# A change to a kernel

A Trainium2 kernel in Tile. Each change is traced through the code before it is run; then its result is given, and at the end why.

## The inputs

From the reference program:

~~~python
D_MODEL = 1024
BATCH = 1
SEQ = 128
DEPTH = 4
DEC_BATCH = 1
DEC_SEQ = 256
PAST_LEN = 128
GRID_W = 64
N_MIXERS = 3
N_MLA = (DEPTH + 2) // 3
N_HGRN = (DEPTH + 1) // 3
N_SWA = DEPTH // 3
MLA_HEADS = 8
MLA_Q_LORA = 512
MLA_KV_LORA = 256
MLA_NOPE_DIM = 128
MLA_ROPE_DIM = 64
MLA_V_DIM = 128
MLA_SCALE = (MLA_NOPE_DIM + MLA_ROPE_DIM) ** -0.5
HG_HEADS = 8
HG_DK = D_MODEL // HG_HEADS
HG_DV = D_MODEL // HG_HEADS
HG_CHUNK = 32
SWA_HEADS = 16
SWA_KV_HEADS = 4
SWA_GROUP = SWA_HEADS // SWA_KV_HEADS
SWA_HEAD_DIM = 64
SWA_WINDOW = 128
SWA_BLOCK = 128
SWA_SCALE = SWA_HEAD_DIM ** -0.5
D_FF = -(-8 * D_MODEL // (3 * 256)) * 256
Q_BLOCK = 128
ROPE_BASE = 10000.0
NORM_EPS = 1e-6
NEG_INF = -1e30
kernel_name = 'hybrid_dit_mla_hgrn2_swa_step'
F32 = jnp.float32
~~~

The reference program's inputs, by name, type and shape:

~~~text
x_prompt: float32 [1, 128, 1024]
x_sample: float32 [1, 256, 1024]
cache_mla_ckv: float32 [1, 2, 128, 256]
cache_mla_krope: float32 [1, 2, 128, 64]
state_hgrn: float32 [1, 1, 2, 8, 128, 128]
cache_swa_k: float32 [1, 1, 128, 4, 64]
cache_swa_v: float32 [1, 1, 128, 4, 64]
c: float32 [1, 1024]
c_ctx: float32 [1024]
ada_w: float32 [4, 1024, 6144]
ada_b: float32 [4, 6144]
norm_mix: float32 [4, 1024]
norm_ffn: float32 [4, 1024]
ffn_w_gate: float32 [4, 1024, 2816]
ffn_w_up: float32 [4, 1024, 2816]
ffn_w_down: float32 [4, 2816, 1024]
final_norm: float32 [1024]
mla_w_dq: float32 [2, 1024, 512]
mla_q_norm: float32 [2, 512]
mla_w_uq: float32 [2, 512, 1536]
mla_w_dkv: float32 [2, 1024, 320]
mla_kv_norm: float32 [2, 256]
mla_w_uk: float32 [2, 256, 1024]
mla_w_uv: float32 [2, 256, 1024]
mla_w_o: float32 [2, 1024, 1024]
hg_w_q: float32 [1, 1024, 1024]
hg_w_f: float32 [1, 2, 1024, 1024]
hg_w_i: float32 [1, 1024, 1024]
hg_w_g: float32 [1, 1024, 1024]
hg_o_norm: float32 [1, 128]
hg_w_o: float32 [1, 1024, 1024]
hg_lb_logits: float32 [2, 4, 1024]
swa_w_q: float32 [1, 1024, 1024]
swa_w_k: float32 [1, 1024, 256]
swa_w_v: float32 [1, 1024, 256]
swa_w_o: float32 [1, 1024, 1024]
swa_sink: float32 [1, 16]
~~~

## The kernel

This version passes the check below. Parts that the changes do not touch are left out, as marked.

~~~python
from contextlib import ExitStack, nullcontext
import ml_dtypes
import numpy as np
import concourse.bacc as _bacc
import concourse.bass as bass
import concourse.tile as tile
from concourse import mybir
from concourse.bass_utils import run_bass_kernel_spmd
F32 = mybir.dt.float32
F32R = mybir.dt.float32r
BF16 = mybir.dt.bfloat16
I32 = mybir.dt.int32
AF = mybir.ActivationFunctionType
ALU = mybir.AluOpType
AX = mybir.AxisListType
PSUM = bass.MemoryType.PSUM
P = 128
D = 1024
KD = 8
T = 384
TB = 386
NC = 128
DEPTH = 4
NFF = 22
EPS = 1e-6
GRID_W = 64
MLA_SCALE = 192 ** -0.5
SWA_SCALE = 64 ** -0.5
GROUPS = ((0, 0, NC), (1, NC, T))
SWAP16 = list(range(16, 32)) + list(range(16))
FEED = 0.5
WB = 3
RB = 4
AB = 3
LAG = 2
C_GAIN = 0
C_QN = 72
C_KVN = 80
C_ON = 84
C_SINK = 85
C_LB = 101
C_ADAB = 165
C_CC = 357
C_N = 373
def build(nc, tc, ia, oa, layers=range(DEPTH)):
    with ExitStack() as top:
        _build(nc, tc, ia, oa, layers, top)
def _build(nc, tc, ia, oa, layers, top):
    V, S, G, TE, SP = nc.vector, nc.scalar, nc.gpsimd, nc.tensor, nc.sync
    const = top.enter_context(tc.tile_pool(name="const", bufs=1))
    wp = top.enter_context(tc.tile_pool(name="wp", bufs=1))
    hp = top.enter_context(tc.tile_pool(name="hp", bufs=1))
    tp = top.enter_context(tc.tile_pool(name="tp", bufs=2))
    pacc = top.enter_context(tc.tile_pool(name="pacc", bufs=2, space=PSUM))
    patt = top.enter_context(tc.tile_pool(name="patt", bufs=3, space=PSUM))
    pmis = top.enter_context(tc.tile_pool(name="pmis", bufs=1, space=PSUM))
    def acc():
        return pacc.tile([P, 512], F32, tag="acc", name="acc")
    def scp():
        return patt.tile([P, 512], F32, tag="sc", name="scps")
    def ttp():
        return patt.tile([P, 512], F32, tag="tt", name="ttps", bufs=2)
    def misp():
        return pmis.tile([P, 512], F32, tag="mis", name="misps")
    rot = [0]
    def acc6():
        rot[0] += 1
        return (acc, scp)[rot[0] % 2]()
    cst = const.tile([P, C_N], F32, name="cst")
    SP.dma_start(out=cst, in_=ia["cst"])
    xT = const.tile([P, KD, T], F32, name="xT")
    idsel = const.tile([P, 134], F32, name="idsel")
    ident, sel4, sel2 = idsel[:, 0:128], idsel[:, 128:132], idsel[:, 132:134]
    gains = cst[:, C_GAIN:C_QN].rearrange("p (a k) -> p a k", k=8)
    epst = const.tile([P, 1], F32, name="epst")
    V.memset(epst, EPS)
    ones = {}
    for n in (1024, 512, 256, 128):
        ones[n] = const.tile([P, P], F32, name=f"ones{n}")
        G.memset(ones[n], 1.0 / n)
    cond = const.tile([P, 8, 32], F32, name="cond")
    V.memset(cond, 0.0)
    last_silu = [S.activation(out=cond[:, :, 0:2], in_=cst[:, C_CC:C_CC + 16].rearrange("p (k v) -> p k v", v=2),
                              func=AF.Silu)]
    cbc = const.tile([P, 2, 1024], F32, name="cbc")
    def ln_exp():
        with tc.issue_after(last_silu[0].ins):
            S.preload_act_table_set("natural_log_exp_and_others")
# ... lines 89 to 93 left out
    def wsplit(src, cols, keep=False):
        raw = wp.tile([P, 1024], F32, tag="raw", name="raw", bufs=RB)
        d = SP.dma_start(out=raw[:, :cols], in_=src)
        hi = wp.tile([P, 1024], F32R, tag="whi", name="whi", bufs=WB)
        lo = wp.tile([P, 1024], F32R, tag="wlo", name="wlo", bufs=WB)
        a = S.activation(out=hi[:, :cols], in_=raw[:, :cols], func=AF.Copy)
        b = V.tensor_tensor(out=lo[:, :cols], in0=raw[:, :cols], in1=hi[:, :cols].bitcast(F32), op=ALU.subtract)
        ada_tick(d.ins, a.ins, b.ins)
        return (hi, lo, raw) if keep else (hi, lo)
    def mm3(out, ah, al, bh, bl, start, stop):
        TE.matmul(out, lhsT=ah, rhs=bh, start=start, stop=False)
        TE.matmul(out, lhsT=ah, rhs=bl, start=False, stop=False)
        TE.matmul(out, lhsT=al, rhs=bh, start=False, stop=stop)
    def gemm(ps, w, n, xh, xl, k0=0, off=0, start=True, stop=True):
        hi, lo = w
        for k in range(n):
            c = slice(off + k * 128, off + (k + 1) * 128)
            mm3(ps, hi[:, c], lo[:, c], xh[:, k0 + k], xl[:, k0 + k],
                start and k == 0, stop and k == n - 1)
    def rstd_of(sumsq, n, r):
# ... lines 114 to 116 left out
        y = tp.tile([P, T], F32, tag="rsy", name="rsy", bufs=1)
        t = tp.tile([P, T], F32, tag="rst", name="rst", bufs=1)
        S.activation(out=r, in_=ps, func=AF.Ln, bias=epst)
        S.activation(out=y, in_=r, func=AF.Exp, scale=-0.5)
        V.tensor_tensor(out=t, in0=y, in1=y, op=ALU.mult)
        V.scalar_tensor_tensor(out=t, in0=ps, scalar=EPS, in1=t, op0=ALU.add, op1=ALU.mult)
        V.tensor_scalar(out=t, in0=t, scalar1=-0.5, scalar2=1.5, op0=ALU.mult, op1=ALU.add)
        V.tensor_tensor(out=r, in0=y, in1=t, op=ALU.mult)
        return r
    class SumSq:
        def __init__(self, tag, count, split=False):
            self.t = tp.tile([P, T], F32, tag="ss" + tag, name="ss" + tag, bufs=1)
            self.n = 0
            self.count = count
            self.split = split
            self.parts = [self.t]
        def add(self, src, bias=None):
            q = self.t if self.n == 0 else tp.tile([P, T], F32, tag="sq", name="sq")
            if bias is None:
                S.activation(out=q, in_=src, func=AF.Square)
            else:
                for v, c0, c1 in GROUPS:
                    S.activation(out=q[:, c0:c1], in_=src[:, c0:c1], func=AF.Square, bias=bias[:, v:v + 1])
            self.n += 1
            if self.n == self.count and self.split:
                self.parts.append(q)
            elif self.n > 1:
                V.tensor_tensor(out=self.t, in0=self.t, in1=q, op=ALU.add)
    mods = {}
    def mod_of(L):
        if L not in mods:
            mods[L] = const.tile([P, 6, 8, 2], F32, tag="mod", name="mod", bufs=2)
        return mods[L]
    def ada_pe(L, seg, tag, bufs, x_at=()):
        mod = mod_of(L)
        ps = ttp()
        for k in range(8):
# ... lines 154 to 156 left out
            raw = wp.tile([P, 1024], F32, tag=tag, name="araw", bufs=bufs)
# ... lines 158 to 162 left out
        sb = wp.tile([P, 1024], F32, tag=tag, name="adasb", bufs=bufs)[:, 0:512]
        S.activation(out=sb, in_=ps, func=AF.Copy)
# ... lines 165 to 169 left out
        bias = cst[:, b0:b0 + 8].rearrange("p (c j) -> p c j", j=4).unsqueeze(3).to_broadcast([P, 2, 4, 2])
        V.tensor_tensor(out=mod[:, seg].rearrange("p (c j) v -> p c j v", j=4), in0=src, in1=bias, op=ALU.add)
    def ada_pair(L, g, tag, bufs):
        mod = mod_of(L)
        ps = ttp()
        for k in range(8):
            for hf in range(2):
                raw = wp.tile([P, 1024], F32, tag=tag, name="araw", bufs=bufs)
# ... lines 178 to 184 left out
        sb = wp.tile([P, 1024], F32, tag=tag, name="adasb", bufs=bufs)[:, 0:512]
        S.activation(out=sb, in_=ps, func=AF.Copy)
# ... lines 187 to 190 left out
        dst = mod[:, 2 * g:2 * g + 2].rearrange("p s (c j) v -> p (s c) j v", j=4)
        b0 = C_ADAB + L * 48 + g * 16
        bias = cst[:, b0:b0 + 16].rearrange("p (c j) -> p c j", j=4).unsqueeze(3).to_broadcast([P, 4, 4, 2])
        V.tensor_tensor(out=dst, in0=src, in1=bias, op=ALU.add)
    prods, sums = [], []
    def ada_start(d):
        L, seg, k = feed.pop(0)
        raw = wp.tile([P, 1024], F32, tag="araw", name="araw", bufs=AB)
        with tc.issue_after(d) if d else nullcontext():
            SP.dma_start(out=raw, in_=ia["adaT"][L, seg * 8 + k])
        pr = wp.tile([P, 1024], F32, tag="apr", name="apr", bufs=1)
        G.tensor_tensor(out=pr, in0=raw, in1=cbc[:, 0], op=ALU.mult)
        G.tensor_tensor(out=raw, in0=raw, in1=cbc[:, 1], op=ALU.mult)
        prods.append([LAG, L, seg, k, (pr, raw)])
    def ada_sum(a):
        _, L, seg, k, pr = prods.pop(0)
        with tc.issue_after(a) if a else nullcontext():
            for v in range(2):
                S.activation(out=pr[v], in_=pr[v], func=AF.Copy, accum_out=mod_of(L)[:, seg, k, v:v + 1])
        if k == 7:
            sums.append([1, L, seg])
    def ada_bias(b):
        _, L, seg = sums.pop(0)
        b0 = C_ADAB + L * 48 + seg * 8
        mod = mods[L]
        with tc.issue_after(b) if b else nullcontext():
            V.tensor_tensor(out=mod[:, seg], in0=mod[:, seg],
                            in1=cst[:, b0:b0 + 8].unsqueeze(2).to_broadcast([P, 8, 2]), op=ALU.add)
    def ada_tick(d, a, b):
        while sums and sums[0][0] <= 0:
            ada_bias(b)
        while prods and prods[0][0] <= 0:
            ada_sum(a)
        for q in prods + sums:
            q[0] -= 1
        credit[0] += credit[1]
        while credit[0] >= 1.0 and feed:
            credit[0] -= 1.0
            ada_start(d)
    def ada_jobs(L, segs):
        feed.extend((L, seg, k) for seg in segs for k in range(8))
    def need(L, *segs):
        def late(q, o):
            return any(x[o] == L and x[o + 1] in segs for x in q)
        while late(feed, 0):
            ada_start(None)
        while late(prods, 1):
            ada_sum(None)
        while late(sums, 1):
            ada_bias(None)
    class Norm:
        def __init__(self, L, which):
            need(L, 3 * which + 1)
            self.L, self.which = L, which
            mod = mods[L]
            self.A = tp.tile([P, 8, 2], F32, tag="modA", name="modA")
            gi = L if which == 0 else 4 + L
            V.scalar_tensor_tensor(out=self.A, in0=mod[:, 3 * which + 1], scalar=1.0,
                                   in1=gains[:, gi].unsqueeze(2).to_broadcast([P, 8, 2]),
                                   op0=ALU.add, op1=ALU.mult)
            self.hh = hp.tile([P, KD, TB], F32R, tag="hh", name="hh")
            self.hl = hp.tile([P, KD, TB], F32R, tag="hl", name="hl")
            self.ss = SumSq("x", KD)
        def shift(self):
            need(self.L, 3 * self.which)
            B = mods[self.L][:, 3 * self.which]
            S.activation(out=self.hh[:, :, T:TB], in_=B, func=AF.Copy)
            V.tensor_tensor(out=self.hl[:, :, T:TB], in0=B, in1=self.hh[:, :, T:TB].bitcast(F32), op=ALU.subtract)
        def chunk(self, k):
            self.ss.add(xT[:, k])
            for v, c0, c1 in GROUPS:
                a = self.A[:, k, v:v + 1]
                S.activation(out=self.hh[:, k, c0:c1], in_=xT[:, k, c0:c1], func=AF.Copy, scale=a)
                V.scalar_tensor_tensor(out=self.hl[:, k, c0:c1], in0=xT[:, k, c0:c1], scalar=a,
                                       in1=self.hh[:, k, c0:c1].bitcast(F32), op0=ALU.mult, op1=ALU.subtract)
        def done(self):
            self.r = rstd_of(self.ss.parts, 1024, tp.tile([P, T], F32, tag="rh", name="rh", bufs=1))
        def proj(self, src, pool):
            if early:
                return early.pop(0)
            w = wsplit(src, 1024)
            ps = pool()
            gemm(ps[:, :TB], w, 8, self.hh, self.hl)
            b = tp.tile([P, 2], F32, tag="hb", name="hb", bufs=8)
            V.tensor_copy(out=b, in_=ps[:, T:TB])
            return self.scaled(ps), b
        def scaled(self, ps):
            t = tp.tile([P, T], F32, tag="ev", name="ev", bufs=3)
            V.tensor_tensor(out=t, in0=ps[:, :T], in1=self.r, op=ALU.mult)
            return t
    class Final:
        def __init__(self):
            self.ss = SumSq("x", KD, True)
        def shift(self):
            pass
        def chunk(self, k):
            self.ss.add(xT[:, k])
            S.activation(out=xT[:, k], in_=xT[:, k], func=AF.Copy, scale=gains[:, 8, k:k + 1])
        def done(self):
            self.r = rstd_of(self.ss.parts, 1024, tp.tile([P, T], F32, tag="rh", name="rh", bufs=1))
    def residual(L, which, m, ps, nxt):
        for v, c0, c1 in GROUPS:
            V.scalar_tensor_tensor(out=xT[:, m, c0:c1], in0=ps[:, c0:c1],
                                   scalar=mods[L][:, 3 * which + 2, m, v:v + 1],
                                   in1=xT[:, m, c0:c1], op0=ALU.mult, op1=ALU.add)
        nxt.chunk(m)
    def proj_out(L, src, oh, ol):
        while extra:
            extra.pop(0)()
        need(L, 2)
        nxt = Norm(L, 1)
        nxt.shift()
        for m in range(8):
            w = wsplit(src[m], 1024)
            ps = acc()
            gemm(ps[:, :T], w, 8, oh, ol)
            residual(L, 0, m, ps, nxt)
        nxt.done()
        return nxt
    def addb(eng, out, t, b, rows=slice(0, P), cols=(0, T)):
        for v, c0, c1 in GROUPS:
            c0, c1 = max(c0, cols[0]), min(c1, cols[1])
            if c0 >= c1:
                continue
            o = out[:, c0 - cols[0]:c1 - cols[0]]
            if eng is S:
                S.activation(out=o, in_=t[rows, c0:c1], func=AF.Identity, bias=b[rows, v:v + 1])
            else:
                eng.tensor_scalar(out=o, in0=t[rows, c0:c1], scalar1=b[rows, v:v + 1], scalar2=None, op0=ALU.add)
    def ohl():
        return (hp.tile([P, KD, T], F32R, tag="bh", name="oh"), hp.tile([P, KD, T], F32R, tag="bl", name="ol"))
    def to_tokens(dst, t, pool):
        ps = pool()
        for i in range(3):
            TE.transpose(ps[:, i * 128:(i + 1) * 128], t[:, i * 128:(i + 1) * 128], ident)
        S.activation(out=dst, in_=ps[:, :T].rearrange("p (t c) -> p t c", t=3), func=AF.Copy)
    def load_tab(pool):
        tab = pool.tile([P, 2, 256], F32, name="tab")
        SP.dma_start(out=tab, in_=ia["tab"][:, 0:512].rearrange("p (a t) -> p a t", a=2))
        return tab
    def rope(tab, dst, z, tmp_pool):
        sh = tmp_pool.tile([P, 256], F32, tag="rsh", name="rsh", bufs=1)
        V.stream_shuffle(out=sh, in_=z, mask=SWAP16)
        t1 = tmp_pool.tile([P, 256], F32, tag="rt1", name="rt1", bufs=1)
        G.tensor_tensor(out=t1, in0=z, in1=tab[:, 0], op=ALU.mult)
        V.tensor_tensor(out=sh, in0=sh, in1=tab[:, 1], op=ALU.mult)
        for d, rows in dst:
            V.tensor_tensor(out=d, in0=t1[rows], in1=sh[rows], op=ALU.add)
    def softmax_pt(pool, psA, psB, scale, sink, ptb):
        m3 = pool.tile([P, 3], F32, tag="m3", name="m3")
        V.tensor_reduce(out=m3[:, 0:1], in_=psA[:, 0:128], axis=AX.X, op=ALU.max)
        V.tensor_reduce(out=m3[:, 1:2], in_=psA[:, 128:512], axis=AX.X, op=ALU.max)
        V.tensor_reduce(out=m3[:, 2:3], in_=psB[:, 0:384], axis=AX.X, op=ALU.max)
        nm = pool.tile([P, 3], F32, tag="nm", name="nm")
        if sink is None:
            V.tensor_scalar(out=nm, in0=m3, scalar1=-scale, scalar2=None, op0=ALU.mult)
        else:
            V.tensor_scalar(out=nm, in0=m3, scalar1=-scale, scalar2=sink[1], op0=ALU.mult, op1=ALU.min)
        pr = pool.tile([P, 896], F32, tag="pr", name="pr")
        s3 = pool.tile([P, 3], F32, tag="s3", name="s3")
        for i, (src, c0, c1) in enumerate(((psA[:, 0:128], 0, 128), (psA[:, 128:512], 128, 512),
                                           (psB[:, 0:384], 512, 896))):
            S.activation(out=pr[:, c0:c1], in_=src, func=AF.Exp, scale=scale, bias=nm[:, i:i + 1],
                         accum_out=s3[:, i:i + 1])
        if sink is not None:
            es = pool.tile([P, 3], F32, tag="es", name="es")
            S.activation(out=es, in_=nm, func=AF.Exp, bias=sink[0])
            V.tensor_tensor(out=s3, in0=s3, in1=es, op=ALU.add)
        r3 = pool.tile([P, 3], F32, tag="r3", name="r3")
        V.reciprocal(out=r3, in_=s3)
        for i, (c0, c1) in enumerate(((0, 128), (128, 512), (512, 896))):
            V.tensor_scalar(out=pr[:, c0:c1], in0=pr[:, c0:c1], scalar1=r3[:, i:i + 1], scalar2=None,
                            op0=ALU.mult)
        pt = pool.tile([P, 896], F32, tag="pt", name="pt", bufs=ptb)
        order = [0, 1, 4, 2, 5, 3, 6]
        t1 = ttp()
        for i, b in enumerate(order[:4]):
            TE.transpose(t1[:, i * 128:(i + 1) * 128], pr[:, b * 128:(b + 1) * 128], ident)
        S.activation(out=pt[:, 0:512], in_=t1, func=AF.Copy)
        t2 = ttp()
        for i, b in enumerate(order[4:]):
            TE.transpose(t2[:, i * 128:(i + 1) * 128], pr[:, b * 128:(b + 1) * 128], ident)
        V.tensor_copy(out=pt[:, 512:896], in_=t2[:, 0:384])
        return pt
    def pv(out, v, c0, c1, pt, **kw):
        TE.matmul(out[:, 0:128], lhsT=v[:, 0, c0:c1], rhs=pt[:, 0:128], start=True, stop=True, **kw)
        for j in range(3):
            TE.matmul(out[:, 128:384], lhsT=v[:, 1 + j, c0:c1], rhs=pt[:, 128 + 256 * j:384 + 256 * j],
                      start=j == 0, stop=j == 2, **kw)
    def mla(L, j, H):
        with ExitStack() as es:
            p1 = es.enter_context(tc.tile_pool(name="mla1", bufs=1))
            p2 = es.enter_context(tc.tile_pool(name="mla2", bufs=2))
            tab = load_tab(p1)
            ckv = p1.tile([P, 2, 512], F32, name="ckv")
            SP.dma_start(out=ckv[:, :, 384:512], in_=ia["cckv"][j])
            kr = [p1.tile([P, 512], F32, name=f"kr{e}") for e in range(2)]
# ... lines 388 to 391 left out
            for b in range(2):
                t, hb = H.proj(ia["dkv"][j, b], acc6)
                kss.add(t, hb)
                c = C_KVN + 2 * j + b
                for v, c0, c1 in GROUPS:
                    V.tensor_scalar(out=ckv[:, b, c0:c1], in0=t[:, c0:c1], scalar1=hb[:, v:v + 1],
                                    scalar2=cst[:, c:c + 1], op0=ALU.add, op1=ALU.mult)
            rk = rstd_of(kss.parts, 256, p1.tile([P, T], F32, tag="rq", name="rk"))
            ch = p1.tile([P, 2, 512], F32R, name="ch")
            cl = p1.tile([P, 2, 512], F32R, name="cl")
# ... lines 402 to 405 left out
            SP.dma_start(out=oa["o_ckv"][j], in_=ckv[:, :, 0:NC])
            t, hb = H.proj(ia["dkv"][j, 2], acc6)
            for e in range(2):
                rows = slice(64 * e, 64 * e + 64)
                addb(S, kr[e][rows], t, hb, rows, (0, NC))
            z = p2.tile([P, 256], F32, tag="z", name="z")
            addb(S, z, t, hb, cols=(NC, T))
            rope(tab, [(kr[e][64 * e:64 * e + 64, NC:T], slice(64 * e, 64 * e + 64)) for e in range(2)], z, p2)
            SP.dma_start(out=oa["o_krope"][j], in_=kr[0][0:64, 0:NC])
            qss = SumSq("m", 4)
            qh = p1.tile([P, 4, T], F32R, name="qh")
            ql = p1.tile([P, 4, T], F32R, name="ql")
            for b in range(4):
                t, hb = H.proj(ia["dq"][j, b], acc6)
                qss.add(t, hb)
                c = C_QN + 4 * j + b
                for v, c0, c1 in GROUPS:
                    V.tensor_scalar(out=t[:, c0:c1], in0=t[:, c0:c1], scalar1=hb[:, v:v + 1],
                                    scalar2=cst[:, c:c + 1], op0=ALU.add, op1=ALU.mult)
                S.activation(out=qh[:, b], in_=t, func=AF.Copy)
                V.tensor_tensor(out=ql[:, b], in0=t, in1=qh[:, b].bitcast(F32), op=ALU.subtract)
            rq = rstd_of(qss.parts, 512, p1.tile([P, T], F32, tag="rq", name="rq"))
            oh, ol = ohl()
            vh = [hp.tile([P, 4, 512], F32, tag=n, name="v") for n in ("hh", "hl")]
            uqw = {}
            for hpair in range(4):
                if extra:
                    extra.pop(0)()
                if hpair % 2 == 0:
                    hf = hpair // 2
                    wh, wl = wsplit(ia["uv"][j, hf], 1024)
                    for t in range(4):
                        ps = acc()
                        for k in range(2):
                            c = slice(k * 512, (k + 1) * 512)
# ... lines 441 to 447 left out
                for b in range(3):
                    gb = 3 * hpair + b
                    if gb % 2 == 0:
                        uqw = wsplit(ia["uq"][j, gb // 2], 1024)
                    ps = acc()
                    gemm(ps[:, :T], uqw, 4, qh, ql, off=(gb % 2) * 512)
                    qt = p2.tile([P, T], F32, tag="qn", name="qn", bufs=5)
                    if b < 2:
                        V.tensor_tensor(out=qt, in0=ps[:, :T], in1=rq, op=ALU.mult)
                    else:
                        V.tensor_tensor(out=qt[:, :NC], in0=ps[:, :NC], in1=rq[:, :NC], op=ALU.mult)
                        z = p2.tile([P, 256], F32, tag="z", name="z")
                        V.tensor_tensor(out=z, in0=ps[:, NC:T], in1=rq[:, NC:T], op=ALU.mult)
                        rope(tab, [(qt[:, NC:T], slice(0, P))], z, p2)
                    qn.append(qt)
                for e in range(2):
                    h = 2 * hpair + e
                    ps = acc()
                    off = (h % 4) * 256
                    gemm(ps, ukw, 2, ch, cl, off=off)
                    kn = p2.tile([P, 512], F32, tag="kn", name="kn")
                    S.activation(out=kn, in_=ps, func=AF.Copy)
                    psA, psB = scp(), scp()
                    for out, qs, ks in ((psA[:, 0:128], 0, slice(0, 128)), (psA[:, 128:512], 1, slice(128, 512)),
# ... lines 472 to 474 left out
                        TE.matmul(out, lhsT=qn[2][:, qc], rhs=kr[e][:, ks], start=False, stop=True)
                    pt = softmax_pt(p2, psA, psB, MLA_SCALE, None, 1)
                    po = misp()
                    pv(po, vh[h // 4], h % 4 * 128, (h % 4 + 1) * 128, pt)
# ... lines 479 to 481 left out
    def swa(L, H):
        with ExitStack() as es:
            p1 = es.enter_context(tc.tile_pool(name="swa1", bufs=1))
            p2 = es.enter_context(tc.tile_pool(name="swa2", bufs=2))
            tab = load_tab(p1)
            bm = p1.tile([P, 384], BF16, name="bm")
            SP.dma_start(out=bm, in_=ia["bm"])
            nsink = p1.tile([P, 16], F32, name="nsink")
            V.tensor_scalar(out=nsink, in0=cst[:, C_SINK:C_SINK + 16], scalar1=-1.0, scalar2=None, op0=ALU.mult)
            kz = [[p1.tile([P, 512], F32, name=f"kz{b}{e}") for e in range(2)] for b in range(2)]
            v = p1.tile([P, 4, 256], F32, name="sv")
            SP.dma_start(out=v[:, 3], in_=ia["cv"])
            for b in range(2):
                t, hb = H.proj(ia["sk"][b], acc6)
                for e in range(2):
                    rows = slice(64 * e, 64 * e + 64)
                    V.memset(kz[b][e][64 * (1 - e):64 * (1 - e) + 64, :], 0.0)
                    SP.dma_start(out=kz[b][e][rows, 384:512], in_=ia["ck"][b, rows])
                    addb(S, kz[b][e][rows], t, hb, rows, (0, NC))
                z = p2.tile([P, 256], F32, tag="z", name="z")
                addb(S, z, t, hb, cols=(NC, T))
                rope(tab, [(kz[b][e][64 * e:64 * e + 64, NC:T], slice(64 * e, 64 * e + 64)) for e in range(2)], z, p2)
                for e in range(2):
                    rows = slice(64 * e, 64 * e + 64)
                    SP.dma_start(out=oa["o_sk"][b, rows], in_=kz[b][e][rows, 0:NC])
            for b in range(2):
                t, hb = H.proj(ia["sv"][b], acc6)
                addb(V, t, t, hb)
                to_tokens(v[:, 0:3, b * 128:(b + 1) * 128], t, acc6)
            SP.dma_start(out=oa["o_sv"], in_=v[:, 0])
            oh, ol = ohl()
            for blk in range(8):
                b = blk // 4
                t, hb = H.proj(ia["sq"][blk], acc)
                qt = p2.tile([P, T], F32, tag="qt", name="qt")
                addb(S, qt, t, hb, cols=(0, NC))
                z = p2.tile([P, 256], F32, tag="z", name="z")
                addb(S, z, t, hb, cols=(NC, T))
                rope(tab, [(qt[:, NC:T], slice(0, P))], z, p2)
                pts = []
                for e in range(2):
# ... lines 523 to 530 left out
                    sk = (cst[:, C_SINK + si:C_SINK + si + 1], nsink[:, si:si + 1])
                    pts.append(softmax_pt(p2, psA, psB, SWA_SCALE, sk, 2))
                po = misp()
                for e in range(2):
# ... lines 535 to 539 left out
    def lower_bounds(p1):
        lg = cst[:, C_LB:C_LB + 64].rearrange("p (d a h) -> p d a h", d=2, a=4)
        mx = p1.tile([P, 2, 8], F32, name="lbmx")
        V.tensor_tensor(out=mx, in0=lg[:, :, 0], in1=lg[:, :, 1], op=ALU.max)
        for a in (2, 3):
            V.tensor_tensor(out=mx, in0=mx, in1=lg[:, :, a], op=ALU.max)
        e = p1.tile([P, 2, 4, 8], F32, name="lbe")
        V.tensor_tensor(out=e, in0=lg, in1=mx.unsqueeze(2).to_broadcast([P, 2, 4, 8]), op=ALU.subtract)
        S.activation(out=e, in_=e, func=AF.Exp)
        sm = p1.tile([P, 2, 8], F32, name="lbs")
        V.tensor_tensor(out=sm, in0=e[:, :, 0], in1=e[:, :, 1], op=ALU.add)
        for a in (2, 3):
            V.tensor_tensor(out=sm, in0=sm, in1=e[:, :, a], op=ALU.add)
        V.reciprocal(out=sm, in_=sm)
        p0 = p1.tile([P, 2, 8], F32, name="lbp0")
        V.tensor_tensor(out=p0, in0=e[:, :, 0], in1=sm, op=ALU.mult)
        lb = p1.tile([P, 2, 8], F32, name="lb")
        V.tensor_tensor(out=lb, in0=e[:, :, 1], in1=sm, op=ALU.mult)
        V.tensor_tensor(out=lb, in0=lb, in1=p0, op=ALU.add)
        V.tensor_tensor(out=lb, in0=lb, in1=p0, op=ALU.subtract)
        om = p1.tile([P, 2, 8], F32, name="lbom")
        V.tensor_scalar(out=om, in0=lb, scalar1=-1.0, scalar2=1.0, op0=ALU.mult, op1=ALU.add)
        return lb, om
    def rsqrt_small(pool, x):
        n = x.shape[-1]
        V.tensor_scalar(out=x, in0=x, scalar1=1.0 / P, scalar2=EPS, op0=ALU.mult, op1=ALU.add)
        t = pool.tile([P, n], I32, tag="rqt", name="rqt")
        V.tensor_scalar(out=t, in0=x.bitcast(I32), scalar1=1, scalar2=None, op0=ALU.logical_shift_right)
        y = pool.tile([P, n], F32, tag="rqy", name="rqy")
        V.tensor_scalar(out=y.bitcast(I32), in0=t, scalar1=-1, scalar2=0x5f3759df, op0=ALU.mult, op1=ALU.add)
        q = pool.tile([P, n], F32, tag="rqq", name="rqq")
        for _ in range(3):
            V.tensor_tensor(out=q, in0=y, in1=y, op=ALU.mult)
            V.scalar_tensor_tensor(out=q, in0=q, scalar=-0.5, in1=x, op0=ALU.mult, op1=ALU.mult)
            V.scalar_tensor_tensor(out=y, in0=q, scalar=1.5, in1=y, op0=ALU.add, op1=ALU.mult)
        return y
    def hgrn(L, H):
        with ExitStack() as es:
            p1 = es.enter_context(tc.tile_pool(name="hg1", bufs=1))
            p2 = es.enter_context(tc.tile_pool(name="hg2", bufs=2))
            lm = p1.tile([P, 7, 128], mybir.dt.uint8, name="lm")
            lw = wp.tile([P, 1024], I32, tag="araw", name="lw", bufs=AB)
            SP.dma_start(out=lw[:, 0:896], in_=ia["lm"].rearrange("p a s -> p (a s)"))
            V.tensor_copy(out=lm.rearrange("p a s -> p (a s)"), in_=lw[:, 0:896])
            one = p1.tile([P, 1], F32, name="one")
            V.memset(one, 1.0)
            lb, om = lower_bounds(p1)
            oh, ol = ohl()
            for hpair in range(4):
                q = p1.tile([P, 2, T], F32, tag="q", name="q")
                g = p1.tile([P, 2, T], F32, tag="g", name="g")
                K2 = p2.tile([P, 2, 2, T], F32, tag="K2", name="K2")
                f2 = p1.tile([P, 2, 2, T], F32, tag="f2", name="f2")
                Q2 = p1.tile([P, 2, 2, T], F32, tag="Q2", name="Q2")
                v = p1.tile([P, 3, 256], F32, tag="v", name="hv")
                def head_proj(i, e):
                    h = 2 * hpair + e
                    t, hb = H.proj(ia["hw"][i, h], acc)
                    if i == 4:
                        addb(V, t, t, hb)
                        to_tokens(v[:, :, e * 128:(e + 1) * 128], t, acc)
                        return
                    sg = p2.tile([P, T], F32, tag="sg", name="sg", bufs=1)
                    for vv, c0, c1 in GROUPS:
                        last_silu[0] = S.activation(out=sg[:, c0:c1], in_=t[:, c0:c1], func=AF.Sigmoid,
                                                    bias=hb[:, vv:vv + 1])
                    if i in (0, 3):
                        for vv, c0, c1 in GROUPS:
                            V.scalar_tensor_tensor(out=(q if i == 0 else g)[:, e, c0:c1], in0=t[:, c0:c1],
                                                   scalar=hb[:, vv:vv + 1], in1=sg[:, c0:c1],
                                                   op0=ALU.add, op1=ALU.mult)
                    else:
                        d = i - 1
                        V.tensor_scalar(out=f2[:, d, e], in0=sg, scalar1=om[:, d, h:h + 1],
                                        scalar2=lb[:, d, h:h + 1], op0=ALU.mult, op1=ALU.add)
                        S.activation(out=K2[:, d, e], in_=f2[:, d, e], func=AF.Identity, scale=-1.0, bias=one)
                for i in (1, 2, 0, 4, 3):
                    for e in range(2):
                        head_proj(i, e)
                st = p1.tile([P, 2, 2, 128], F32, tag="st", name="st")
                for d in range(2):
                    SP.dma_start(out=st[:, d], in_=ia["st"][d, 2 * hpair:2 * hpair + 2].rearrange("h k v -> k h v"))
                att = p1.tile([P, 2, 3, 128], F32, tag="attm", name="attm")
                K = [K2[:, d].rearrange("p e t -> p (e t)") for d in range(2)]
                Q = [Q2[:, 1 - d].rearrange("p e t -> p (e t)") for d in range(2)]
                f = [f2[:, d].rearrange("p e t -> p (e t)") for d in range(2)]
                qf = q.rearrange("p e t -> p (e t)")
                def level(Lt, rhs, mask):
                    for e in range(2):
                        ps = scp()
                        for t in range(3):
                            tt = slice(t * 128, (t + 1) * 128)
                            TE.matmul(ps[:, tt], lhsT=Lt[:, e, tt], rhs=rhs(e, t), start=True, stop=True)
                        pv3 = ps[:, :T].rearrange("p (t s) -> p t s", t=3)
                        if mask is None:
                            V.tensor_tensor(out=att[:, e], in0=pv3,
                                            in1=ident.unsqueeze(1).to_broadcast([P, 3, 128]), op=ALU.mult)
                        else:
                            V.copy_predicated(out=att[:, e],
                                              mask=lm[:, mask].unsqueeze(1).to_broadcast([P, 3, 128]), data=pv3)
                Lt = p2.tile([P, 2, T], F32, tag="Lt", name="Lt")
                V.tensor_tensor(out=Lt, in0=K2[:, 0], in1=K2[:, 1], op=ALU.add)
                level(Lt, lambda e, t: q[:, e, t * 128:(t + 1) * 128], None)
                for d in range(2):
                    V.tensor_tensor(out=Q[d], in0=qf, in1=f[d], op=ALU.mult)
                Fprev = f2.rearrange("p d e t -> p d (e t)")
                for i in range(7):
                    hs = 1 << i
                    n = 768 // (2 * hs)
                    def half(t, x):
                        return t.rearrange("p (n two h) -> p n two h", two=2, h=hs)[:, :, x]
                    Lt = p2.tile([P, 2, T], F32, tag="Lt", name="Lt")
                    Lf = Lt.rearrange("p e t -> p (e t)")
                    for d in range(2):
                        S.activation(out=half(Lf, d), in_=half(K[d], d), func=AF.Copy)
                    def rhs(e, t):
                        base = Q2[:, 0, e, t * 128:(t + 1) * 128]
                        return bass.AP(tensor=base.tensor, offset=base.offset,
                                       ap=[list(base.ap[0]), [2 * hs, 64 // hs], [768 + hs, 2], [1, hs]])
                    level(Lt, rhs, i)
                    Fh = Fprev.rearrange("p d (n two) -> p d n two", two=2)
                    Fn = p1.tile([P, 2, n], F32, tag=f"F{i}", name="F")
                    def edge(d, x):
                        return Fh[:, d, :, x].unsqueeze(2).to_broadcast([P, n, hs])
                    G.tensor_tensor(out=half(K[0], 0), in0=half(K[0], 0), in1=edge(0, 1), op=ALU.mult)
                    V.tensor_tensor(out=half(K[1], 1), in0=half(K[1], 1), in1=edge(1, 0), op=ALU.mult)
                    V.tensor_tensor(out=half(Q[0], 1), in0=half(Q[0], 1), in1=edge(0, 0), op=ALU.mult)
                    V.tensor_tensor(out=half(Q[1], 0), in0=half(Q[1], 0), in1=edge(1, 1), op=ALU.mult)
                    V.tensor_tensor(out=Fn, in0=Fh[:, :, :, 0], in1=Fh[:, :, :, 1], op=ALU.mult)
                    Fprev = Fn
                s1 = p1.tile([P, 2, 2, 128], F32, tag="s1", name="s1")
                for e in range(2):
                    ps = ttp()
                    for d in range(2):
                        for t in range(2):
                            tk = t * (1 + d)
                            TE.transpose(ps[:, (2 * d + t) * 128:(2 * d + t + 1) * 128],
                                         K2[:, d, e, tk * 128:(tk + 1) * 128], ident)
                    kt = p2.tile([P, 512], F32, tag="kt", name="kt", bufs=1)
                    S.activation(out=kt, in_=ps, func=AF.Copy)
                    ps = ttp()
                    vc = slice(e * 128, (e + 1) * 128)
                    for d in range(2):
                        for t in range(2):
                            c = slice((2 * d + t) * 128, (2 * d + t + 1) * 128)
                            TE.matmul(ps[:, c], lhsT=kt[:, c], rhs=v[:, t * (1 + d), vc], start=True, stop=True)
                    so = p1.tile([P, 2, 128], F32, tag="so", name="so")
                    for d in range(2):
                        S.activation(out=so[:, d], in_=ps[:, 2 * d * 128:(2 * d + 1) * 128], func=AF.Copy)
                        SP.dma_start(out=oa["o_st"][d, 2 * hpair + e], in_=so[:, d])
                        fc = 3 * e + 1 + d
                        V.scalar_tensor_tensor(out=s1[:, d, e], in0=st[:, d, e], scalar=Fprev[:, d, fc:fc + 1],
                                               in1=ps[:, (2 * d + 1) * 128:(2 * d + 2) * 128],
                                               op0=ALU.mult, op1=ALU.add)
                m6 = p2.tile([P, 6], F32, tag="m6", name="m6")
                pos = []
                for e in range(2):
                    vc = slice(e * 128, (e + 1) * 128)
                    po = scp()
                    for t in range(3):
                        tt = slice(t * 128, (t + 1) * 128)
                        TE.matmul(po[:, tt], lhsT=att[:, e, t], rhs=v[:, t, vc], start=True, stop=t == 0)
                        if t > 0:
                            sf = st if t == 1 else s1
                            sb = s1 if t == 1 else st
                            TE.matmul(po[:, tt], lhsT=Q2[:, 1, e, tt], rhs=sf[:, 0, e], start=False, stop=False)
                            TE.matmul(po[:, tt], lhsT=Q2[:, 0, e, tt], rhs=sb[:, 1, e], start=False, stop=True)
                    sq = tp.tile([P, T], F32, tag="sq", name="sq")
                    for t in range(3):
                        tt = slice(t * 128, (t + 1) * 128)
                        S.activation(out=sq[:, tt], in_=po[:, tt], func=AF.Square,
                                     accum_out=m6[:, 3 * e + t:3 * e + t + 1])
                    pos.append(po)
                r6 = rsqrt_small(p2, m6)
                for e in range(2):
                    h = 2 * hpair + e
                    o = p2.tile([P, T], F32, tag="o", name="o", bufs=1)
                    for t in range(3):
                        tt = slice(t * 128, (t + 1) * 128)
                        S.activation(out=o[:, tt], in_=pos[e][:, tt], func=AF.Copy, scale=r6[:, 3 * e + t:3 * e + t + 1])
                    ps = ttp()
                    for t in range(3):
                        tt = slice(t * 128, (t + 1) * 128)
                        TE.transpose(ps[:, tt], o[:, tt], ident)
                    o2 = p2.tile([P, T], F32, tag="o2", name="o2", bufs=1)
                    V.scalar_tensor_tensor(out=o2, in0=ps[:, :T], scalar=cst[:, C_ON:C_ON + 1], in1=g[:, e],
                                           op0=ALU.mult, op1=ALU.mult)
                    S.activation(out=oh[:, h], in_=o2, func=AF.Copy)
                    V.tensor_tensor(out=ol[:, h], in0=o2, in1=oh[:, h].bitcast(F32), op=ALU.subtract)
            ln_exp()
            return proj_out(L, ia["ho"], oh, ol)
    def ffn(L, H, make_next):
        with ExitStack() as es:
            p1 = es.enter_context(tc.tile_pool(name="ff1", bufs=1))
            p2 = es.enter_context(tc.tile_pool(name="ff2", bufs=2))
            if not started:
                started.append(1)
                SP.dma_start(out=cbc, in_=ia["cbc"])
                last_silu[0] = S.activation(out=cbc, in_=cbc, func=AF.Silu)
                credit[1] = FEED
            bh, bl = ohl()
            ah = p1.tile([P, NFF - KD, T], F32R, name="ah")
            al = p1.tile([P, NFF - KD, T], F32R, name="al")
            for f in range(NFF):
                tg, bg = H.proj(ia["gu"][L, f, 0], acc)
                tu, bu = H.proj(ia["gu"][L, f, 1], scp)
                s = p2.tile([P, T], F32, tag="s", name="s")
                for v, c0, c1 in GROUPS:
                    last_silu[0] = S.activation(out=s[:, c0:c1], in_=tg[:, c0:c1], func=AF.Silu, bias=bg[:, v:v + 1])
                for v, c0, c1 in GROUPS:
                    V.scalar_tensor_tensor(out=s[:, c0:c1], in0=tu[:, c0:c1], scalar=bu[:, v:v + 1],
                                           in1=s[:, c0:c1], op0=ALU.add, op1=ALU.mult)
                dh, dl = (bh[:, f], bl[:, f]) if f < KD else (ah[:, f - KD], al[:, f - KD])
                S.activation(out=dh, in_=s, func=AF.Copy)
                V.tensor_tensor(out=dl, in0=s, in1=dh.bitcast(F32), op=ALU.subtract)
            ln_exp()
            need(L, 5)
            nxt = make_next()
            nxt.shift()
            for m in range(8):
                ps = acc6()
                for k0, n in ((0, 8), (8, 8), (16, 6)):
                    w = wsplit(ia["dn"][L, m, :, k0 * 128:(k0 + n) * 128], n * 128)
                    xh, xl, kk = (bh, bl, 0) if k0 == 0 else (ah, al, k0 - KD)
                    gemm(ps[:, :T], w, n, xh, xl, k0=kk, start=k0 == 0, stop=k0 == 16)
                residual(L, 1, m, ps, nxt)
            nxt.done()
            return nxt
# ... lines 768 to 776 left out
    H = Norm(layers[0], 0)
    lead = 3 if layers[0] == 0 else 0
    firsts = [wsplit(ia["dkv"][0, b], 1024, True) for b in range(lead)]
    for k in range(KD):
# ... lines 781 to 783 left out
    for hi, lo, _ in firsts:
# ... lines 785 to 790 left out
    if lead:
        bp = tp.tile([P, T], F32, tag="sq", name="bp")[:, 0:256].rearrange("p (k c) -> p k c", c=32)
        V.memset(bp, 0.0)
        V.tensor_copy(out=bp[:, :, 0:2], in_=mods[0][:, 0])
        ps = ttp()
        for b in range(lead):
            for k in range(8):
# ... lines 798 to 801 left out
        sb = tp.tile([P, T], F32, tag="sq", name="bsb")
        S.activation(out=sb, in_=ps[:, 0:T], func=AF.Copy)
        pt = misp()
        for b in range(lead):
            TE.matmul(pt[:, 2 * b:2 * b + 2], lhsT=sb[:, b * 128:(b + 1) * 128], rhs=sel2, start=True, stop=True)
            hb = tp.tile([P, 2], F32, tag="hb", name="hb", bufs=8)
            V.tensor_copy(out=hb, in_=pt[:, 2 * b:2 * b + 2])
            early.append((heads[b], hb))
    for n, L in enumerate(layers):
        if L % 3 == 0:
            H = mla(L, L // 3, H)
        elif L % 3 == 1:
            H = hgrn(L, H)
        else:
            H = swa(L, H)
        H = ffn(L, H, (lambda: Norm(layers[n + 1], 0)) if n + 1 < len(layers) else Final)
    for k0, k1 in ((0, 2), (2, 4), (4, 6), (6, 7), (7, 8)):
        (G if k0 == 6 else V).tensor_tensor(out=xT[:, k0:k1], in0=xT[:, k0:k1],
                                            in1=H.r.unsqueeze(1).to_broadcast([P, k1 - k0, T]), op=ALU.mult)
        (S if k0 in (2, 6) else SP).dma_start(out=oa["o_y"][:, k0:k1], in_=xT[:, k0:k1])
def _blk(w):
    k, m = w.shape
    return np.ascontiguousarray(w.reshape(k // 128, 128, m // 128, 128).transpose(2, 1, 0, 3)
                                .reshape(m // 128, 128, k))
def _mov(w, n):
    k, m = w.shape
    kc = 1024 // n
    a = w.reshape(k // (128 * kc), kc, 128, m // n, n).transpose(3, 0, 2, 1, 4)
    return np.ascontiguousarray(a.reshape(m // n, k // (128 * kc), 128, 1024))
def _fm(a):
    return np.moveaxis(a.reshape(a.shape[:-1] + (a.shape[-1] // 128, 128)), -1, 0).reshape(128, -1)
SWA_ORDER = [4 * (2 * b + e) + r for b in range(2) for r in range(4) for e in range(2)]
def _tables():
    inv = (np.float32(10000.0) ** (-np.arange(16, dtype=np.float32) / np.float32(16))).astype(np.float32)
    t = np.arange(256)
    pos = np.stack([t // GRID_W, t % GRID_W]).astype(np.float32)
    ang = (pos[:, None, :] * inv[None, :, None]).astype(np.float32).astype(np.float64)
    cos, sin = np.cos(ang), np.sin(ang)
    c64 = np.concatenate([np.concatenate([cos[a], cos[a]]) for a in range(2)])
    s64 = np.concatenate([np.concatenate([-sin[a], sin[a]]) for a in range(2)])
    i = np.arange(128)
    sel4 = (i[:, None] % 64) == np.array([0, 1, 32, 33])[None]
    sel2 = (i[:, None] % 32) == np.arange(2)[None]
    tab = np.concatenate([np.tile(c64, (2, 1)), np.tile(s64, (2, 1)), np.eye(128), sel4, sel2],
                         axis=1).astype(np.float32)
    neg = -1e30
    bm = np.concatenate([np.eye(128), np.where(i[None, :] > i[:, None], neg, 0.0),
                         np.where(i[None, :] < i[:, None], neg, 0.0)], axis=1).astype(ml_dtypes.bfloat16)
    x = i[:, None] ^ i[None, :]
    lm = np.stack([(x >> b) == 1 for b in range(7)], axis=1).astype(np.int32)
    return tab, bm, lm
def layout(a, L0=0):
# ... lines 854 to 857 left out
    cst = np.concatenate([
        _fm(np.concatenate([a["norm_mix"], a["norm_ffn"], a["final_norm"][None]])),
        _fm(a["mla_q_norm"]), _fm(a["mla_kv_norm"]), _fm(a["hg_o_norm"]),
        np.broadcast_to(sink[None], (128, 16)), _fm(a["hg_lb_logits"]), _fm(a["ada_b"]),
        np.stack([a["c_ctx"], a["c"][0]], axis=0).reshape(2, 8, 128).transpose(2, 1, 0).reshape(128, 16),
    ], axis=1)
# ... lines 864 to 867 left out
    cc = np.concatenate([a["c_ctx"], a["c"][0]])
    d["cbc"] = np.ascontiguousarray(np.broadcast_to(cc[None], (128, 2048)).reshape(128, 2, 1024))
    d["gu"] = np.stack([np.stack([_blk(a["ffn_w_gate"][L]), _blk(a["ffn_w_up"][L])], axis=1) for L in range(DEPTH)])
    d["dn"] = np.stack([_blk(a["ffn_w_down"][L]) for L in range(DEPTH)])
# ... lines 872 to 885 left out
    d["ckr"] = np.ascontiguousarray(a["cache_mla_krope"][0].transpose(0, 2, 1))
    d["hw"] = np.stack([_blk(w) for w in (a["hg_w_q"][0], a["hg_w_f"][0, 0], a["hg_w_f"][0, 1], a["hg_w_g"][0], a["hg_w_i"][0])])
    d["ho"] = _blk(a["hg_w_o"][0])
    d["st"] = a["state_hgrn"][0, 0]
# ... lines 890 to 896 left out
OUTS = {"o_y": (128, 8, T), "o_ckv": (2, 128, 2, 128), "o_krope": (2, 64, 128), "o_st": (2, 8, 128, 128),
        "o_sk": (2, 128, 128), "o_sv": (128, 256)}
def unlayout(r):
    y = np.ascontiguousarray(r["o_y"].transpose(2, 1, 0).reshape(T, D))
    ckv = r["o_ckv"].transpose(0, 3, 2, 1).reshape(1, 2, 128, 256)
    krope = r["o_krope"].transpose(0, 2, 1).reshape(1, 2, 128, 64)
    st = r["o_st"].reshape(1, 1, 2, 8, 128, 128)
    sk = r["o_sk"].transpose(2, 0, 1).reshape(1, 1, 128, 4, 64)
    sv = r["o_sv"].reshape(1, 1, 128, 4, 64)
    return tuple(np.ascontiguousarray(z) for z in (y[None, :NC], y[None, NC:], ckv, krope, st, sk, sv))
def kernel(**inputs):
    ins = layout(inputs)
    nc = _bacc.Bacc("TRN2", target_bir_lowering=False, num_devices=1)
    ia = {k: nc.dram_tensor(k, v.shape, mybir.dt.from_np(v.dtype), kind="ExternalInput").ap()
          for k, v in ins.items()}
    oa = {k: nc.dram_tensor(k, s, F32, kind="ExternalOutput").ap() for k, s in OUTS.items()}
    with tile.TileContext(nc) as tc:
        build(nc, tc, ia, oa)
    nc.finalize()
    r = run_bass_kernel_spmd(nc, [ins], core_ids=[0])
    return unlayout({k: r.results[0][k] for k in OUTS})
~~~

## The check

Each version is built for the chip and then run in the instruction-level simulator with its race detector on. The run must end, and the outputs must be finite and agree with the reference within bounds. A version can fail by a data race, a semaphore race, a deadlock, NaN or inf, wrong values, a read of memory that it has not written, or a refusal by the build. The simulator fills memory that was never written with NaN and refuses most reads of bytes that still belong to an earlier tile. Tile gives a tile its slot at its first write; tiles of one tag take their slots in the order in which the code first writes them, while other ready work may be reordered; a deadlock over slots is found when the kernel is built. The race detector takes semaphore waits and drains, with what follows from them, as order. Queue order serves between TensorE's matmuls and transposes, except in the row-tile case below; on another engine it does not order a compute instruction's write after an earlier compute instruction's read, whatever the distance. It also counts as data races, when nothing orders them, two engines on one PSUM bank and 32-partition quadrant, reads included; two matmuls from different row tiles of one tiling mode into one bank and quadrant; and two Pool instructions in which different Q7 cores both read or both write the same 16 partitions, the cores being counted from each operand's start partition. A wait on an engine's compute instruction covers its earlier compute instructions. Most reads of SBUF or PSUM bytes last written under another tensor's name are refused, padding included.

## Change 1, to the kernel above

~~~diff
--- before.py
+++ after.py
@@ -585,37 +585,44 @@
             V.memset(one, 1.0)
             lb, om = lower_bounds(p1)
             oh, ol = ohl()
-            for hpair in range(4):
-                q = p1.tile([P, 2, T], F32, tag="q", name="q")
-                g = p1.tile([P, 2, T], F32, tag="g", name="g")
-                K2 = p2.tile([P, 2, 2, T], F32, tag="K2", name="K2")
-                f2 = p1.tile([P, 2, 2, T], F32, tag="f2", name="f2")
+            ev = {}
+            def head_proj(hpair, i, e, D):
+                h = 2 * hpair + e
+                if e == 0:
+                    if i == 1:
+                        D["K2"] = p2.tile([P, 2, 2, T], F32, tag="K2", name="K2")
+                        D["f2"] = p1.tile([P, 2, 2, T], F32, tag="f2", name="f2")
+                    elif i == 0:
+                        D["q"] = p1.tile([P, 2, T], F32, tag="q", name="q")
+                    elif i == 3:
+                        D["g"] = p1.tile([P, 2, T], F32, tag="g", name="g")
+                    elif i == 4:
+                        D["v"] = p1.tile([P, 3, 256], F32, tag="v", name="hv")
+                t, hb = H.proj(ia["hw"][i, h], acc)
+                if ev:
+                    dst, tv = ev.pop(0)
+                    to_tokens(dst, tv, ttp)
+                if i == 4:
+                    addb(V, t, t, hb)
+                    ev[0] = (D["v"][:, :, e * 128:(e + 1) * 128], t)
+                    return
+                sg = p2.tile([P, T], F32, tag="sg", name="sg", bufs=1)
+                for vv, c0, c1 in GROUPS:
+                    last_silu[0] = S.activation(out=sg[:, c0:c1], in_=t[:, c0:c1], func=AF.Sigmoid,
+                                                bias=hb[:, vv:vv + 1])
+                if i in (0, 3):
+                    for vv, c0, c1 in GROUPS:
+                        V.scalar_tensor_tensor(out=D["q" if i == 0 else "g"][:, e, c0:c1], in0=t[:, c0:c1],
+                                               scalar=hb[:, vv:vv + 1], in1=sg[:, c0:c1],
+                                               op0=ALU.add, op1=ALU.mult)
+                else:
+                    d = i - 1
+                    V.tensor_scalar(out=D["f2"][:, d, e], in0=sg, scalar1=om[:, d, h:h + 1],
+                                    scalar2=lb[:, d, h:h + 1], op0=ALU.mult, op1=ALU.add)
+                    S.activation(out=D["K2"][:, d, e], in_=D["f2"][:, d, e], func=AF.Identity, scale=-1.0, bias=one)
+            def scan(hpair, D):
+                q, f2, K2 = D["q"], D["f2"], D["K2"]
                 Q2 = p1.tile([P, 2, 2, T], F32, tag="Q2", name="Q2")
-                v = p1.tile([P, 3, 256], F32, tag="v", name="hv")
-                def head_proj(i, e):
-                    h = 2 * hpair + e
-                    t, hb = H.proj(ia["hw"][i, h], acc)
-                    if i == 4:
-                        addb(V, t, t, hb)
-                        to_tokens(v[:, :, e * 128:(e + 1) * 128], t, acc)
-                        return
-                    sg = p2.tile([P, T], F32, tag="sg", name="sg", bufs=1)
-                    for vv, c0, c1 in GROUPS:
-                        last_silu[0] = S.activation(out=sg[:, c0:c1], in_=t[:, c0:c1], func=AF.Sigmoid,
-                                                    bias=hb[:, vv:vv + 1])
-                    if i in (0, 3):
-                        for vv, c0, c1 in GROUPS:
-                            V.scalar_tensor_tensor(out=(q if i == 0 else g)[:, e, c0:c1], in0=t[:, c0:c1],
-                                                   scalar=hb[:, vv:vv + 1], in1=sg[:, c0:c1],
-                                                   op0=ALU.add, op1=ALU.mult)
-                    else:
-                        d = i - 1
-                        V.tensor_scalar(out=f2[:, d, e], in0=sg, scalar1=om[:, d, h:h + 1],
-                                        scalar2=lb[:, d, h:h + 1], op0=ALU.mult, op1=ALU.add)
-                        S.activation(out=K2[:, d, e], in_=f2[:, d, e], func=AF.Identity, scale=-1.0, bias=one)
-                for i in (1, 2, 0, 4, 3):
-                    for e in range(2):
-                        head_proj(i, e)
                 st = p1.tile([P, 2, 2, 128], F32, tag="st", name="st")
                 for d in range(2):
                     SP.dma_start(out=st[:, d], in_=ia["st"][d, 2 * hpair:2 * hpair + 2].rearrange("h k v -> k h v"))
@@ -642,6 +649,7 @@
                 level(Lt, lambda e, t: q[:, e, t * 128:(t + 1) * 128], None)
                 for d in range(2):
                     V.tensor_tensor(out=Q[d], in0=qf, in1=f[d], op=ALU.mult)
+                yield
                 Fprev = f2.rearrange("p d e t -> p d (e t)")
                 for i in range(7):
                     hs = 1 << i
@@ -667,6 +675,8 @@
                     V.tensor_tensor(out=half(Q[1], 0), in0=half(Q[1], 0), in1=edge(1, 1), op=ALU.mult)
                     V.tensor_tensor(out=Fn, in0=Fh[:, :, :, 0], in1=Fh[:, :, :, 1], op=ALU.mult)
                     Fprev = Fn
+                    yield
+                v = D["v"]
                 s1 = p1.tile([P, 2, 2, 128], F32, tag="s1", name="s1")
                 for e in range(2):
                     ps = ttp()
@@ -691,6 +701,7 @@
                         V.scalar_tensor_tensor(out=s1[:, d, e], in0=st[:, d, e], scalar=Fprev[:, d, fc:fc + 1],
                                                in1=ps[:, (2 * d + 1) * 128:(2 * d + 2) * 128],
                                                op0=ALU.mult, op1=ALU.add)
+                yield
                 m6 = p2.tile([P, 6], F32, tag="m6", name="m6")
                 pos = []
                 for e in range(2):
@@ -711,6 +722,8 @@
                                      accum_out=m6[:, 3 * e + t:3 * e + t + 1])
                     pos.append(po)
                 r6 = rsqrt_small(p2, m6)
+                yield
+                g = D["g"]
                 for e in range(2):
                     h = 2 * hpair + e
                     o = p2.tile([P, T], F32, tag="o", name="o", bufs=1)
@@ -726,6 +739,21 @@
                                            op0=ALU.mult, op1=ALU.mult)
                     S.activation(out=oh[:, h], in_=o2, func=AF.Copy)
                     V.tensor_tensor(out=ol[:, h], in0=o2, in1=oh[:, h].bitcast(F32), op=ALU.subtract)
+                yield
+            prev = cur = None
+            for hpair in range(4):
+                D = {}
+                for slot in range(10):
+                    head_proj(hpair, (1, 2, 0, 4, 3)[slot // 2], slot % 2, D)
+                    if slot < 6 and prev:
+                        next(prev)
+                    if slot == 5:
+                        cur = scan(hpair, D)
+                    if slot >= 5:
+                        next(cur)
+                prev = cur
+            for _ in prev:
+                pass
             ln_exp()
             return proj_out(L, ia["ho"], oh, ol)
     def ffn(L, H, make_next):
~~~

### Trace

1. Hunks in order.
 - Hunk 1 replaces the `for hpair` body head. `ev = {}` is new. `head_proj(hpair, i, e, D)` creates K2/f2/q/g/v at `e == 0` under their old tags. The token transpose of `v` is deferred through `ev[0]` and moves from `acc` to `ttp`. `scan(hpair, D)` becomes a generator taking q, f2, K2 from `D` and creating Q2.
 - Hunk 2 adds a `yield` after Q is formed.
 - Hunk 3 adds a `yield` per level and `v = D["v"]`.
 - Hunk 4 adds a `yield` after s1.
 - Hunk 5 adds a `yield` after r6 and `g = D["g"]`.
 - Hunk 6 adds a `yield` after the head outputs and the driver of ten slots per pair.

2. Python legality. `ev` is a dict, yet `ev.pop(0)` is called. For a dict, `pop(0)` removes key 0, and the only store is `ev[0] = (...)`, so it returns that pair and empties the dict; `if ev:` is then false. `D` becomes a local of `hgrn`, where the module constant is not otherwise used. The `yield`s sit inside `scan`, so `hgrn` stays an ordinary function and `return proj_out(...)` still returns a Norm. A generator object is truthy, so `if slot < 6 and prev` is true exactly from pair 1 on.

3. Do the `next` calls match the yields? Yields: 1 after Q, 7 for levels 0 to 6, 1 after s1, 1 after r6, 1 at the end: 11. Slots 5 to 9 of a pair's own projections give 5 calls; slots 0 to 5 of the following pair give 6. The sum is 11, so no `StopIteration` is raised and the last work segment runs at slot 5. For pair 3, `for _ in prev: pass` runs segments 6 to 11 and ends the generator. Every segment of all four pairs runs.

4. Map of pair p: segment 1 at slot 5, level 0 at slot 6, level 1 at 7, level 2 at 8, level 3 at 9. In pair p+1: level 4 at slot 0, level 5 at 1, level 6 at 2, the s1 segment at 3, outputs and r6 at 4, the final heads at 5. Projections run first in each slot: i=1 at slots 0 and 1, i=2 at 2 and 3, i=0 at 4 and 5, i=4 at 6 and 7, i=3 at 8 and 9.

5. Are operands written before segment 1? It reads both halves of K2 and f2 (slots 0 to 3) and both e of `q` (slots 4 and 5). `head_proj` comes before `next(cur)` at slot 5, so e=1 of `q` has been emitted. Each tile is created at e=0 and stored in that pair's own `D`, so the e=1 call finds it: no KeyError and no NaN.

6. When is `v` complete? Slot 6 stores (v half 0, t6). Slot 7 projects, pops and transposes t6 into columns 0:128, then stores (v half 1, t7). Slot 8 (i=3) projects, pops and transposes t7 into columns 128:256. `ev` is empty from there to the next slot 6. The first read of `v` is the s1 segment, at slot 3 of the next pair, or in the drain loop for pair 3. Both come after slot 8, and `addb(V, t, t, hb)` precedes the store each time, so the transposed values carry their bias.

7. Tag "ev", `bufs=3`. At slot 7, t6 is live while t7 is first written; at slot 8, t8 is first written while t7 still awaits its transpose. At t8's allocation t5 and earlier have had their last code-order use, and t6's transposes were emitted in slot 7. At most two are live across a new write, with three slots. The first-write order t6, t7, t8 needs no release that depends on a later write, so no cycle arises. `hb` has 8 slots and is used within its own slot.

8. Single-buffer tags of p1, now crossed by the next pair.
 - f2: read by `Q[d]` in segment 1 and as `Fprev` at level 0 (slot 6). The next f2 is written at slot 0 of pair p+1, after that. Level 1 onward uses `Fn`.
 - q: last read in segment 1, at slot 5; next written at slot 4 of p+1.
 - v: last read in the output segment, slot 4 of p+1; next written after slot 7 of p+1.
 - g: last read in the final segment, slot 5 of p+1; next written at slot 8.
 - Q2, st, att, F0 to F6, s1: last uses lie in segments at slots 0 to 4 of p+1; the new `scan` starts at slot 5, after `next(prev)`.
 In every case the last old access precedes the new first write in code order, so the wait points backwards and no slot deadlock forms.

9. K2 has two buffers. Pair p's K2 is read and scaled through slot 3 of p+1 while pair p+1 writes its own from slot 0: two live. Pair p+2 writes at its slot 0, long after pair p's last read. At pair 3 the live ones are those of 2 and 3. It fits.

10. PSUM. `acc` has two banks and is now used by the projections alone. `sc` has three: levels use one at a time, and the two `po` tiles of the output segment live from slot 4 to slot 5. The projection between them uses `acc`, and segment 1 of the new scan asks for `scp` only after the final segment's reads are emitted. Could the new level tiles need both `po` freed? The third slot is available first, and the `po` readers wait on nothing of the new scan. `tt` has two: each use is written, evacuated and dropped within one segment or one `to_tokens`. The bank total stays 2+3+2+1 = 8.

11. Bank collisions: `to_tokens` writes a `tt` tile from TensorE and ScalarE reads that same tile; the tile dependency orders them. The Trainium skill's PSUM page says collisions are per bank and quadrant, and separate live tiles hold separate banks here, so concurrent `acc` and `sc` work does not collide. `TE.transpose(ps[:, i*128...], t, ident)` is fp32, SBUF to PSUM: legal operands, same shapes as before.

12. Activation tables: Sigmoid now alternates with scan activations Copy, Square and Identity. The ScalarE page says cheap functions are in every set, naming copy and identity, and the back end puts a load before each activation that needs one; at worst more loads, not wrong values. `last_silu[0]` ends as pair 3's last Sigmoid (slot 9), before `ln_exp()`, so the preload follows every Sigmoid.

13. Other streams. `wsplit` is called in the same order and number (1,2,0,4,3 per pair), so `ada_tick` counts are unchanged, and nothing it issues needs a scan tile. GpSimd's new neighbours of `half(K[0], 0)` products start at partition 0 over all 128, so cores own the same partitions. The hand-built `rhs` pattern uses 768 as the step between the halves of Q2, whose shape is unchanged. No tag or size was added, so SBUF space is the same.

14. Numerics: each pair's scan reads its own `D`; `h = 2 * hpair + e` comes from the parameter in both functions, so pair p's delayed heads still write `oh[:, h]` of p. The arithmetic is unchanged.

15. Weighing: the riskiest new access is f2's single buffer being overwritten by the next pair while the old scan is still running; `Fprev = Fn` after level 0 closes it. The second is the deferred `v`, closed by the pop at slot 8 ahead of `v = D["v"]`'s first read. No fault was found on the printed lines; the forecast is a pass.

Verdict before the run: it passes the check (chance of passing: 88 in 100).

### Result

The version passed the check.

## Why change 1 passed

A near version read memory that it had not written, or went out of bounds:

~~~text
RuntimeError: Attempt to read data for sbuf tensor oh_4623 (id: 705) accessed memory that's potentially conflicting with
  - oh_1883 (line 321, 
~~~

From that version to this one:

~~~diff
--- before.py
+++ after.py
@@ -746,10 +746,9 @@
                 for slot in range(10):
                     head_proj(hpair, (1, 2, 0, 4, 3)[slot // 2], slot % 2, D)
-                    if slot < 6:
-                        if prev:
-                            next(prev)
-                    else:
-                        if slot == 6:
-                            cur = scan(hpair, D)
+                    if slot < 6 and prev:
+                        next(prev)
+                    if slot == 5:
+                        cur = scan(hpair, D)
+                    if slot >= 5:
                         next(cur)
                 prev = cur
~~~

`scan` has 11 yields: one after `Q[d]`, seven in the level loop, one after `s1`, one after `r6`, one after the heads. For pairs 0 to 2 only the driver's `next` calls advance it. Here `if slot >= 5` gives 5 calls and `if slot < 6 and prev` gives 6 more in the next pair, so all 11 segments run. The eleventh writes `oh[:, h]` and `ol[:, h]`. Pair 3 is finished by `for _ in prev`.

The near version created `cur` at `slot == 6`: 4 calls plus 6 make 10. The generators of pairs 0 to 2 stopped at the yield after `r6`, so heads 0 to 5 never reached `oh`. `proj_out(L, ia["ho"], oh, ol)` reads all eight. The message agrees: reading `oh_4623` meets bytes of `oh_1883`, likely an earlier `ohl()` tile under tag "bh".

The rule, from the message and the statement of the check, is that most reads of SBUF or PSUM bytes last written under another tensor's name are refused; the count of 11 comes from the code. Starting at slot 5 is sound because `head_proj` for i=0, e=1 precedes `next(cur)`, so `q`, `f2` and `K2` are whole. The old scan's last uses of `Q2`, `st` and `att` fall at slot 4 and so precede the new writes; at slot 5 `next(prev)` still runs before `next(cur)`.

On a chip. No chip run of this version is shown, and a pass in the simulator leaves that open.

The trace in hindsight. The forecast was right. Step 3 decided it: 11 yields against 5 + 6 calls, with every segment of all four pairs run; the near version's failure is exactly that sum falling to 10. Step 15 ranked the single f2 buffer as the riskiest access instead of this count, though step 3 had closed the count.

Three details are false. Step 8: "next written after slot 7 of p+1"; `v` is next written in slot 7, where `ev.pop(0)` hands t6 to `to_tokens`, as step 6 says. The order after the slot 4 read still holds. Step 8 also puts the last uses of F0 to F6 at slots 0 to 4 of p+1; F0 to F2 are last read at levels 1 to 3, in slots 7 to 9 of pair p, which is earlier still. Step 12 counts Identity among the scan's activations; on the printed lines it is in `head_proj`, for `K2`, and `scan` uses Copy and Square. Neither slip changes the forecast.

The pass settles, for the simulator, the slot order of the single-buffered tags and the deferred `v`. No step rested on left-out lines.

To carry over. When a loop body becomes a generator that a fixed schedule advances, count its yields against the `next` calls each instance receives, first, middle and last, and check that the segment writing the output is reached.
